# A change to a kernel

A Trainium2 kernel in Tile. Each change is traced through the code before it is run; then its result is given, and at the end why.

## The inputs

From the reference program:

~~~python
D_MODEL = 2048
BATCH = 1
SEQ = 256
DEPTH = 1
CHUNK = 64
Q_BLOCK = 128
ROPE_THETA = 10000.0
NORM_EPS = 1e-6
N_HEADS = 16
N_KV_HEADS = 4
HEAD_DIM = 128
ATTN_WIDTH = N_HEADS * HEAD_DIM
KV_WIDTH = N_KV_HEADS * HEAD_DIM
TOPK_MAX = 256
N_IDX_HEADS = 16
IDX_DIM = 64
SSM_EXPAND = 2
SSM_WIDTH = SSM_EXPAND * D_MODEL
SSM_HEAD_DIM = 64
SSM_HEADS = SSM_WIDTH // SSM_HEAD_DIM
SSM_GROUPS = 8
SSM_STATE = 128
CONV_WIDTH = 4
CONV_CH = SSM_WIDTH + 2 * SSM_GROUPS * SSM_STATE
D_FF = -(-8 * D_MODEL // (3 * 256)) * 256
IN_SIZES = (ATTN_WIDTH, KV_WIDTH, KV_WIDTH, N_IDX_HEADS * IDX_DIM, IDX_DIM, N_IDX_HEADS, SSM_WIDTH, CONV_CH, SSM_HEADS)
IN_COLS = sum(IN_SIZES)
kernel_name = 'hybrid_dsa_ssd_block'
_drawn_inputs = setup_inputs
def setup_inputs(seed: int = 0) -> dict:
    key = jax.random.key(seed)
    ks = jax.random.split(key, 20)
    f32 = jnp.float32
    L = DEPTH
    def nrm(k, shape, fan_in):
        return jax.random.normal(k, shape, f32) * (fan_in ** -0.5)
    def gain(k, shape):
        return 1.0 + 0.02 * jax.random.normal(k, shape, f32)
    dt0 = jnp.exp(jax.random.uniform(ks[8], (L, SSM_HEADS), f32, minval=math.log(1e-3), maxval=math.log(1e-1)))
    return {
        'x': jax.random.normal(ks[0], (BATCH, SEQ, D_MODEL), f32),
        'w_in': nrm(ks[1], (L, D_MODEL, IN_COLS), D_MODEL),
        'w_gate': nrm(ks[2], (L, D_MODEL, 2 * D_MODEL), D_MODEL),
        'w_attn_branch': nrm(ks[3], (L, ATTN_WIDTH, D_MODEL), ATTN_WIDTH),
        'w_ssm_branch': nrm(ks[4], (L, SSM_WIDTH, D_MODEL), SSM_WIDTH),
        'w_out': nrm(ks[5], (L, D_MODEL, D_MODEL), D_MODEL),
        'conv_w': nrm(ks[6], (L, CONV_WIDTH, CONV_CH), CONV_WIDTH),
        'conv_b': 0.02 * jax.random.normal(ks[7], (L, CONV_CH), f32),
        'dt_bias': dt0 + jnp.log(-jnp.expm1(-dt0)),
        'a_log': jnp.log(jax.random.uniform(ks[9], (L, SSM_HEADS), f32, minval=1.0, maxval=16.0)),
        'd_skip': 1.0 + 0.1 * jax.random.normal(ks[10], (L, SSM_HEADS), f32),
        'g_ssm_norm': gain(ks[11], (L, SSM_WIDTH)),
        'g_mix': gain(ks[12], (L, D_MODEL)),
        'g_ffn': gain(ks[13], (L, D_MODEL)),
        'w_ffn_in': nrm(ks[14], (L, D_MODEL, 2 * D_FF), D_MODEL),
        'w_ffn_out': nrm(ks[15], (L, D_FF, D_MODEL), D_FF),
        'g_final': gain(ks[16], (D_MODEL,)),
    }
def setup_inputs(seed=0):
    import zlib
    import numpy as np
    out = dict(_drawn_inputs(seed))
    spreads = {}
    factors = {'conv_b': 3.793, 'g_ssm_norm': 5.338, 'g_ffn': 4.174, 'g_final': 2.904}
    for name, (base, spread) in spreads.items():
        noise = np.random.default_rng([zlib.crc32(name.encode()), seed]).standard_normal(out[name].shape)
        drawn = base * np.exp(spread * noise) if base else spread * noise
        out[name] = __import__('jax').numpy.asarray(drawn.astype(out[name].dtype))
    for name, factor in factors.items():
        out[name] = (out[name] * factor).astype(out[name].dtype)
    return out
~~~

## The kernel

This version passes the check below. Parts that the changes do not touch are left out, as marked.

~~~python
import math
from contextlib import ExitStack, nullcontext
import concourse.bass as bass
import concourse.tile as tile
from concourse import mybir
from concourse._compat import with_exitstack
F32 = mybir.dt.float32
F32R = mybir.dt.float32r
AF = mybir.ActivationFunctionType
ALU = mybir.AluOpType
AX = mybir.AxisListType
P = 128
S = 256
T = S // P
D = 2048
KT = D // P
HD = 128
NH = 16
NKV = 4
NIDX = 16
IDX = 64
TOPK = 64
W_SSM = 4096
GROUPS = 8
SH = 64
HPG = SH // GROUPS
DFF = 5632
NPAIR = DFF // 512
EPS = 1e-6
NEG_VIS = -3.0e38
NEG_SEL = -3.4028e38
NEG_BIAS = -1.0e30
PAIR_GROUPS = ((0, 4, (1, 1, 1, 0)), (4, 8, (1, 1, 1, 0)), (8, 11, None))
QUADS = (1, 1, 1, 0)
MIXES = (
    ((0, 0, 0, 0), ()),
    ((1, 1, 0, 0), ((2, 0), (2, 1), (0, 0), (1, 0), (0, 1), (1, 1), (3, 0), (3, 1))),
    ((1, 1, 1, 0), ((3, 0), (3, 1), (0, 0), (1, 0), (2, 0), (0, 1), (1, 1), (2, 1))),
    ((1, 1, 1, 0), ((3, 0), (3, 1), (0, 1), (0, 0), (1, 0), (2, 0), (1, 1), (2, 1))),
)
START = 4
THREE = (10,)
FOUR = (16,)
NHL = 5
AHEAD = 60
PLAIN = 2
def mix_of(block):
    return MIXES[0 if block < PLAIN else 2 if block in THREE else 3 if block in FOUR else 1]
BANK, FREES, LATER = range(3)
C_GM = 0
C_CW = 16
C_CB = 208
C_GF = 256
C_GS = 272
C_DS = 304
C_N = 336
K_ID = 0
K_TRI = 128
K_T = 256
K_CA = 256
K_SA = 384
K_CI = 512
K_SI = 576
K_V0 = 640
K_V1 = 768
K_N = 1024
@with_exitstack
def hybrid_block(ctx, tc, xt, x, consts, cols, heads, gfin, w_a, w_i, w_m, w_g, w_ab, w_sb, w_o, w_f1, w_f2, out):
    nc = tc.nc
    cp = ctx.enter_context(tc.tile_pool(name="cp", bufs=1))
    wraw = ctx.enter_context(tc.tile_pool(name="wraw", bufs=3))
    whi = ctx.enter_context(tc.tile_pool(name="whi", bufs=NHL))
    wlo = ctx.enter_context(tc.tile_pool(name="wlo", bufs=NHL))
    big = ctx.enter_context(tc.tile_pool(name="big", bufs=11))
    mid = ctx.enter_context(tc.tile_pool(name="mid", bufs=8))
    ev = ctx.enter_context(tc.tile_pool(name="ev", bufs=4))
    sm = ctx.enter_context(tc.tile_pool(name="sm", bufs=2))
    smx_ctx = ctx.enter_context(ExitStack())
    smx = smx_ctx.enter_context(tc.tile_pool(name="smx", bufs=2))
    dp = ctx.enter_context(tc.tile_pool(name="dp", bufs=1, space=bass.MemoryType.DRAM))
    uop = smx_ctx.enter_context(tc.tile_pool(name="uop", bufs=1))
    pctx = ctx.enter_context(ExitStack())
    mm = pctx.enter_context(tc.tile_pool(name="mm", bufs=4, space=bass.MemoryType.PSUM))
    trp = pctx.enter_context(tc.tile_pool(name="trp", bufs=4, space=bass.MemoryType.PSUM))
    uid = [0]
    def nm(s):
        uid[0] += 1
        return f"{s}_{uid[0]}"
    def big_t(shape, dt=F32, name="b"):
        return big.tile(shape, dt, tag="s8", name=nm(name))
    def mid_t(shape, dt=F32, name="m"):
        return mid.tile(shape, dt, tag="s4", name=nm(name))
    def ev_t(shape, name):
        return ev.tile(shape, F32, tag="ev", name=nm(name))
    def tr_t(shape, name="tr"):
        return trp.tile(shape, F32, tag="tr", name=nm(name))
    def sd_t(shape, name="sd"):
        return trp.tile(shape, F32, tag="tr", name=nm(name))
    PRE = 3000
    hi_ops = []
    xt_sb = [big_t([P, 8, S], name="xt") for _ in range(2)]
    def load_xt(k0, k1):
        i = k0 // 8
        nc.sync.dma_start(xt_sb[i][:, k0 % 8 : k0 % 8 + k1 - k0, :], xt[:, k0:k1, :])
    kc = cp.tile([P, K_T], F32, name="kc")
    tabs = mid_t([P, K_N - K_T], name="tabs")
    colp = cp.tile([P, C_N], F32, name="colp")
    headp = cp.tile([SH, 2], F32, name="headp")
    ident = kc[:, K_ID : K_ID + P]
    tri = kc[:, K_TRI : K_TRI + P]
    neg_half = cp.tile([P, T], F32, name="neg_half")
    nc.gpsimd.memset(neg_half, -0.5)
    nc.scalar.activation(cp.tile([P, T], F32, name="early"), neg_half, AF.Copy)
    def ccol(base, i):
        return colp[:, base + i : base + i + 1]
    def rstd_of(ssq, n, name, eng=nc.gpsimd):
        w = ssq.shape[1]
        v = sm.tile([P, w], F32, tag="rv", name=nm("rv"))
        eng.tensor_scalar(v, ssq, 1.0 / n, EPS, ALU.mult, ALU.add)
        r = sm.tile([P, w], F32, tag=name, name=nm(name))
        nc.gpsimd.tensor_tensor(r, v, neg_half[:, :w], ALU.pow)
        q = sm.tile([P, w], F32, tag="rq", name=nm("rq"))
# ... lines 123 to 131 left out
    def hl_tiles():
        return whi.tile([P, 1024], F32R, tag="hi", name=nm("hi")), wlo.tile([P, 1024], F32R, tag="lo", name=nm("lo"))
    def gemm(w, first, N, nk, lhs, before=None, late=0):
        ps = [mm.tile([P, 512], F32, tag="mm", name=nm("mm")) if before is None else tr_t([P, 512], "mm") for _ in range(T)]
        held = []
        def one(t, kt, rh, rl):
            lh, ll = lhs(kt, t)
            o = ps[t][:, :N]
            nc.tensor.matmul(o, lh, rh, start=(kt == 0), stop=False)
            nc.tensor.matmul(o, lh, rl, start=False, stop=False)
            nc.tensor.matmul(o, ll, rh, start=False, stop=(kt == nk - 1))
        kt = 0
        for c in range(nk // 4):
            if before is not None:
                before(c)
            with tc.high_priority(PRE):
                raw = wraw.tile([P, 4, 512], F32, tag="raw", name=nm("raw"))
                rawf = raw.rearrange("p k n -> p (k n)")
                if before is None or c > 0:
                    nc.sync.dma_start(rawf[:, : 4 * N], w[first + c])
                else:
                    for q in range(2):
                        first_load = nc.sync.dma_start(rawf[:, q * N : (q + 1) * N], w[first][:, q * N : (q + 1) * N])
            if before is not None and c == 0:
                with tc.issue_after(first_load.ins):
                    before(0, 1)
                    with tc.high_priority(PRE):
                        nc.sync.dma_start(rawf[:, 2 * N : 4 * N], w[first][:, 2 * N : 4 * N])
            for h in range(2):
                src = rawf[:, 2 * h * N : 2 * (h + 1) * N]
                with tc.high_priority(PRE):
                    if nk - late <= kt < nk - 8:
                        hi, lo = mid_t([P, 1024], F32R, name="hi"), mid_t([P, 1024], F32R, name="lo")
                    else:
                        hi, lo = hl_tiles()
                    step = N if before is not None and kt == 0 else 2 * N
                    for q in range(0, 2 * N, step):
                        o = slice(q, q + step)
                        hi_ops.append(nc.scalar.activation(hi[:, o], src[:, o], AF.Copy))
                        nc.vector.tensor_tensor(lo[:, o], src[:, o], hi[:, o].bitcast(F32), ALU.subtract)
                for k in range(2):
                    rh = hi[:, k * N : (k + 1) * N]
                    rl = lo[:, k * N : (k + 1) * N]
                    for t in range(T):
                        if t > 0 and kt >= nk - late:
                            held.append((t, kt, rh, rl))
                        else:
                            one(t, kt, rh, rl)
                    kt += 1
        for a in held:
            one(*a)
        return ps
    def split(dst_hi, dst_lo, src, g=None):
        if g is None:
            nc.scalar.activation(dst_hi, src, AF.Copy)
            nc.vector.tensor_tensor(dst_lo, src, dst_hi.bitcast(F32), ALU.subtract)
        else:
            nc.scalar.activation(dst_hi, src, AF.Copy, scale=g)
            nc.vector.scalar_tensor_tensor(dst_lo, src, g, dst_hi.bitcast(F32), ALU.mult, ALU.subtract)
    def trans_split(src, dst_hi, dst_lo, gbase=None):
        for h in range(2):
            tp = tr_t([P, 2, S])
            for c in range(2):
                for t in range(T):
                    o = (2 * h + c) * P
                    nc.tensor.transpose(tp[:, c, t * P : (t + 1) * P], src(t, o), ident)
            if gbase is None:
                split(dst_hi[:, 2 * h : 2 * h + 2, :], dst_lo[:, 2 * h : 2 * h + 2, :], tp)
            else:
                for c in range(2):
                    k = 2 * h + c
                    split(dst_hi[:, k, :], dst_lo[:, k, :], tp[:, c, :], colp[:, gbase + k : gbase + k + 1])
    ua = [big_t([P, 2, 8, P], F32R, name="ua") for _ in range(4)]
    def xt_of(k):
        return xt_sb[k // 8][:, k % 8, :]
# ... lines 207 to 219 left out
    def lhs_u(k, t):
        q, j = divmod(k, 4)
        return ua[q][:, 0, 2 * j + t, :], ua[q][:, 1, 2 * j + t, :]
    def lhs_of(hi, lo):
        def f(k, t):
            i, j = divmod(k, 8)
            return hi[i][:, j, t * P : (t + 1) * P], lo[i][:, j, t * P : (t + 1) * P]
        return f
    def lhs_quads(tiles):
        def f(k, t):
            a = tiles[k // 4]
            return a[:, 0, k % 4, t * P : (t + 1) * P], a[:, 1, k % 4, t * P : (t + 1) * P]
        return f
    wzf = smx.tile([P, 512], F32, tag="rtmp", name="wz")[:, :256]
# ... lines 234 to 244 left out
    onec = cp.tile([P, 1], F32, name="onec")
    nc.gpsimd.memset(onec, 1.0)
    rstd = cp.tile([P, T], F32, name="rstd")
    def rs(t):
        return rstd[:, t : t + 1]
    rope = smx.tile([P, 384], F32, tag="rope", bufs=1, name="rope")
    def rope_apply(dst, src, t, nh, half):
# ... lines 252 to 254 left out
        tmp = smx.tile([P, 512], F32, tag="rtmp", name=nm("rtmp"))
# ... lines 256 to 265 left out
        nc.vector.tensor_tensor(tv[:, :, 1, :], sv[:, :, 0, :], sb_, ALU.mult)
        nc.vector.tensor_tensor(dv[:, :, 0, :], dv[:, :, 0, :], tv[:, :, 0, :], ALU.subtract)
        nc.vector.tensor_tensor(dv[:, :, 1, :], dv[:, :, 1, :], tv[:, :, 1, :], ALU.add)
    widx = smx.tile([P, T, NIDX], F32, tag="widx", bufs=1, name="widx")
    dcols = cp.tile([P, 4, SH], F32, name="dcols")
    acum_d = dp.tile([SH, 384], F32, name="acum_d")
    kbd_h = mid_t([P, 2, S], F32R, name="kbdh")
    kbd_l = mid_t([P, 2, S], F32R, name="kbdl")
    isc = [cp.tile([P, P * (t + 1)], F32, name=f"isc{t}") for t in range(T)]
    inits = [tabs[:, K_V0 - K_T : K_V0 - K_T + P], tabs[:, K_V1 - K_T : K_V1 - K_T + S]]
    seen = [False] * T
    def operand_sums(f):
        sub = lambda o, a, b: nc.vector.tensor_tensor(o, a, b, ALU.subtract)
        nc.vector.tensor_tensor(f[:, 4, :], f[:, 1, :], f[:, 3, :], ALU.add)
        sub(f[:, 5, :], f[:, 4, :], f[:, 0, :])
        sub(f[:, 6, :], f[:, 2, :], f[:, 5, :])
        sub(f[:, 7, :], f[:, 0, :], f[:, 1, :])
    us = uop.tile([P, 2, 2, 3, P], F32R, name="us")
    us = [us[:, 0], us[:, 1]]
    uf = []
    for q in range(2):
        f = big_t([P, 8, P], name="uf")
        uf.append(f)
        for k in range(2):
            o = f[:, 2 * k : 2 * k + 2, :].rearrange("p t n -> p (t n)")
            nc.scalar.activation(o, xt_of(4 * q + k), AF.Copy, scale=ccol(C_GM, 4 * q + k))
        operand_sums(f)
        split(us[q][:, 0], us[q][:, 1], f[:, 4:7, :])
    manual = ctx.enter_context(ExitStack())
    manual.enter_context(tc.manual_schedule(engines={mybir.EngineType.PE, mybir.EngineType.Activation}))
    clock, events, count = [0], [], [0]
    sevens, closing = [False], [False]
    def plan_step(job, n):
        n, kind = n if isinstance(n, tuple) else (n, BANK)
        count[0] += 1
        events.append((clock[0] + n, count[0], kind, job))
    def advance(job):
        try:
            plan_step(job, next(job["steps"]))
        except StopIteration:
            job["done"] = True
    def job_of(steps):
        job = {"steps": steps, "done": False}
        advance(job)
        return job
    def finish(job, till=lambda: False):
        while not job["done"] and not till():
            events[:] = [e for e in events if e[3] is not job]
            advance(job)
    def tick(n):
        clock[0] += n
        flush()
        pump()
        fired = False
        for e in sorted(events, key=lambda e: e[:2]):
            if e[0] > clock[0] or e not in events or e[2] != FREES and sevens[0] or e[2] == BANK and (fired or closing[0]):
                continue
            events.remove(e)
            fired = fired or e[2] == BANK
            advance(e[3])
    chunks = []
    def mixed_chunks(w, first, N, mix):
        return [(w, first + 2 * q + part, N, bool(mix[0][q] and part == 0)) for q, part in mix[1]]
    for i in range(2 + GROUPS + 1 + NKV):
        chunks += [(w_m, 8 * i + c, 512, False) for c in range(8)] if i < PLAIN else mixed_chunks(w_m, 8 * i, 512, mix_of(i))
        if i == 2:
            chunks += mixed_chunks(w_i, 0, 384, MIXES[1])
        if 3 <= i <= 2 + GROUPS:
            chunks += [(w_sb, 4 * (i - 3) + c, 512, False) for c in range(4)]
    for i in range(2):
        chunks += mixed_chunks(w_g, 8 * i, 512, mix_of(15 + i))
    ready = {}
    room = [NHL]
    lows = []
    newest = [None]
    def flush():
        for f in lows:
            f()
        lows.clear()
    def feed():
        raws = []
        def load(n):
            w, i, N, _ = chunks[n]
            raw = wraw.tile([P, 4, 512], F32, tag="raw", name=nm("raw")).rearrange("p k n -> p (k n)")
            with tc.high_priority(PRE):
                nc.sync.dma_start(raw[:, : 4 * N], w[i])
            raws.append(raw)
        load(0)
        load(1)
        for n, (w, i, N, seven) in enumerate(chunks):
            raw = raws.pop(0)
            b = ready[n] = {}
            def part(src, *keys):
                w = src.shape[1]
                hi, lo = (v[:, :w] for v in hl_tiles())
                nc.scalar.activation(hi, src, AF.Copy)
                flush()
                def low():
                    newest[0] = nc.vector.tensor_tensor(lo, src, hi.bitcast(F32), ALU.subtract).ins
                lows.append(low)
                u = w // len(keys)
                for j, k in enumerate(keys):
                    b[k] = hi[:, j * u : (j + 1) * u], lo[:, j * u : (j + 1) * u]
            def ask():
                while room[0] == 0:
                    yield
                room[0] -= 1
            tile_of = lambda j, m=1: raw[:, j * N : (j + m) * N]
            if seven:
                yield from ask()
                flush()
                ta, tb = (mid_t([P, 1024], name="ts")[:, : 2 * N] for _ in range(2))
                nc.vector.tensor_tensor(ta, tile_of(2, 2), tile_of(1, 2), ALU.subtract)
                part(tile_of(0, 2), 0, 1)
                if n + 2 < len(chunks):
                    load(n + 2)
                yield from ask()
                part(ta, 4, 5)
                nc.vector.tensor_tensor(tb[:, :N], tile_of(3), ta[:, :N], ALU.subtract)
                nc.vector.tensor_tensor(tb[:, N:], tile_of(0), tb[:, :N], ALU.subtract)
                yield from ask()
                part(tb, 6, 7)
                yield from ask()
                part(tile_of(3), 3)
            else:
                for k in range(2):
                    yield from ask()
                    part(tile_of(2 * k, 2), k)
                    if k == 0 and n + 2 < len(chunks):
                        load(n + 2)
    feeder = feed()
    def pump():
        next(feeder, None)
    at = [0]
    def operand(n, key):
        if key not in ready.get(n, ()):
            pump()
        flush()
        return ready[n][key]
    def give():
        room[0] += 1
        pump()
    def products(ps, left, alloc, a, uses):
        begun = set()
        for c, b in uses:
            if c not in ps:
                ps[c] = alloc(c)
                begun.add(c)
        for x, part in ((a[0], 0), (a[0], 1), (a[1], 0)):
            for c, b in uses:
                left[c] -= 1
                nc.tensor.matmul(ps[c], x, b[part], start=c in begun, stop=left[c] == 0)
                begun.discard(c)
    def plain_chunk(ps, left, alloc, a_of, n, cuts, edge, done=None, close=False):
        steps = [(k, t) for k in range(2) for t in range(T)]
        if edge:
            steps.sort(key=lambda u: u[1])
        for k, t in steps:
            hi, lo = operand(n, k)
            products(ps, left, alloc, a_of(k, t), [((t, i), (hi[:, o : o + m], lo[:, o : o + m])) for i, (o, m) in enumerate(cuts)])
            if t == T - 1:
                give()
            if done is not None and k == 1:
                done(t)
            closing[0] = close and (k, t) >= (0, 1)
            tick(6)
        closing[0] = False
    def bank(n):
        return lambda c: mm.tile([P, 512], F32, tag="mm", name=nm("mm"))[:, :n]
    def plain(nk, N, lhs, done):
        ps = {}
        left = {(t, i): 3 * nk for t in range(T) for i in range(2)}
        for c in range(nk // 2):
            n = at[0]
            at[0] += 1
            first, last = c == 0, c == nk // 2 - 1
            plain_chunk(ps, left, bank(N), lambda k, t: lhs(2 * c + k, t), n, ((0, N), (N, N)), first or last,
                        (lambda t: done(t, ps[t, 0], ps[t, 1])) if last else None)
    last_add = [None]
    third = None
    def mixed(block=None, alloc=ev_t, N=512, scaled=False):
        mix, order = MIXES[1] if block is None else mix_of(block)
        n7 = sum(mix)
        left = {1: 3 * n7, 5: 3 * n7, 6: 3 * n7, 7: 3 * n7, (1, 1): 3 * (KT - 2 * n7)}
        left.update({c: 3 * (KT - n7) for c in ((0, 0), (0, 1), (1, 0))})
        ps, x = {}, {}
        get = lambda c: tr_t([P, 512], f"p{c}")[:, :N] if isinstance(c, int) else bank(N)(c)
        def add(o, i, v):
            last_add[0] = nc.vector.tensor_tensor(x[o], ps[i], x[v], ALU.add).ins
        def done(t):
            for i, o in enumerate(((1, 2), (3, 4))[t]):
                if i == 0 and scaled:
                    last_add[0] = nc.vector.scalar_tensor_tensor(x[o], ps[t, i], rs(t), x[o], ALU.mult, ALU.add).ins
                else:
                    add(o, (t, i), o)
        made = 0
        for j, (q, part) in enumerate(order):
            n = at[0]
            at[0] += 1
            if not (mix[q] and part == 0):
                k0 = 0 if not mix[q] and part == 0 else 4
                last = j == len(order) - 1
                if last and scaled:
                    for t in range(T):
                        nc.scalar.activation(x[2 * t + 1], x[2 * t + 1], AF.Copy, scale=rs(t))
                plain_chunk(ps, left, get, lambda k, t: op_u(q, k0 + 2 * k + t), n, ((0, N), (N, N)), j == 0 or last, done if last else None, j + 1 < len(order) and mix[order[j + 1][0]] and order[j + 1][1] == 0)
                continue
            finish(third if mix[2] else operands)
            sevens[0] = True
            made += 1
            for m, (c, l, r) in enumerate(((1, 0, 1), ((0, 0), 2, 0), (7, 1, 5), (5, 8, 4), (6, 9, 6), ((1, 0), 3, 7), ((0, 1), 12, 3))):
                products(ps, left, get, op_u(q, 13 if l == 1 and q == 2 else l), [(c, operand(n, r))])
                if m % 2 or m == 6:
                    give()
                if made == n7:
                    if c == 1:
                        xa, xb = alloc([P, T, 512], name="xa"), alloc([P, T, 512], name="xb")
                        x.update({1: xa[:, 0, :N], 3: xa[:, 1, :N], 2: xb[:, 0, :N], 4: xb[:, 1, :N]})
                        nc.scalar.activation(x[1], ps[1], AF.Copy)
                    elif c == 6:
                        add(2, 6, 1)
                        add(3, 7, 2)
                        add(4, 5, 3)
                        add(2, 5, 2)
                tick(3)
            sevens[0] = made < n7
        return (x[1], x[3]), (x[2], x[4])
    def index_pairs(tok, npair, h0):
        for pr in range(npair):
            tq = tr_t([P, S])
            for t in range(T):
                nc.tensor.transpose(tq[:, t * P : (t + 1) * P], tok[:, t, pr * P : (pr + 1) * P], ident)
            tmp = mid_t([P, 2, S], F32R, name="qtmp")
            qh, ql = tmp[:, 0, :], tmp[:, 1, :]
            nc.scalar.activation(qh, tq, AF.Copy)
            yield (3, FREES)
            nc.vector.tensor_tensor(ql, tq, qh.bitcast(F32), ALU.subtract)
            yield 15
            for t in range(T):
                n = P * (t + 1)
                dots = sd_t([P, 2, S])
                tt = slice(t * P, (t + 1) * P)
                nc.tensor.matmul(dots[:, :, :n], qh[:, tt], kbd_h[:, :, :n], start=True, stop=False)
                nc.tensor.matmul(dots[:, :, :n], qh[:, tt], kbd_l[:, :, :n], start=False, stop=False)
                nc.tensor.matmul(dots[:, :, :n], ql[:, tt], kbd_h[:, :, :n], start=False, stop=True)
                rl = smx.tile([P, 2, S], F32, tag="rtmp", name=nm("relu"))
                nc.scalar.activation(rl[:, :, :n], dots[:, :, :n], AF.Relu)
# ... lines 513 to 519 left out
    def head_steps():
        raw = big_t([P, T, 400], name="rawa")
        for t in range(T):
            nc.scalar.activation(raw[:, t, :], ps_a[t][:, :400], AF.Copy)
        yield (6, FREES)
        sq2 = sm.tile([P, T, 2], F32, tag="sq2", bufs=1, name="sq2")
        xin = [big_t([P, D], name="xin") for _ in range(T)]
        for t in range(T):
            nc.scalar.dma_start(xin[t], x[t * P : (t + 1) * P, :])
# ... lines 529 to 534 left out
        ssq = sm.tile([P, T], F32, tag="ssq", name="ssq_x")
# ... lines 536 to 542 left out
        yield (3, FREES)
        wk0 = mid_t([P, 1024], name="wk0")
        wk1 = mid_t([P, 1024], name="wk1")
        kdup = wk0[:, 0:256].rearrange("p (t n) -> p t n", t=T)
        dtok = wk0[:, 256:384].rearrange("p (t n) -> p t n", t=T)
# ... lines 548 to 559 left out
        tp = tr_t([P, S])
# ... lines 561 to 593 left out
        tp = tr_t([P, S])
# ... lines 595 to 604 left out
        tp = tr_t([P, 4, SH])
# ... lines 606 to 608 left out
    def operand_steps():
        for q, f in enumerate(uf):
            nc.scalar.activation(ua[q][:, 0, 1, :], f[:, 7, :], AF.Copy)
        yield (6, FREES)
        for q, f in enumerate(uf):
            nc.vector.tensor_tensor(ua[q][:, 1, 1, :], f[:, 7, :], ua[q][:, 0, 1, :].bitcast(F32), ALU.subtract)
    def third_steps():
# ... lines 616 to 629 left out
        yield (6, LATER)
    def op_u(q, i):
        if i < 8:
            return ua[q][:, 0, i, :], ua[q][:, 1, i, :]
        j = {8: 0, 9: 1, 12: 2, 13: 3}[i]
        return us[q][:, 0, j, :], us[q][:, 1, j, :]
    def index_steps(v):
# ... lines 637 to 646 left out
        for t in range(T):
            for r in range(TOPK // 8):
                m8 = sm.tile([P, 8], F32, tag="m8", name=nm("m8"))
# ... lines 650 to 654 left out
    for _ in range(3):
# ... lines 656 to 679 left out
    def convs(v, cb, dst):
        for n in range(2):
            yield 6
            yield from conv_steps(v[n], cb + n, dst[:, 4 * n : 4 * n + 4, :])
    bT = big_t([P, 8, S], name="bT")
    cT = big_t([P, 8, S], name="cT")
    def plain_u():
        xa, xb = ev_t([P, T, 512], name="xa"), ev_t([P, T, 512], name="xb")
        def done(t, *banks):
            for v, p in zip((xa, xb), banks):
                nc.scalar.activation(v[:, t, :], p, AF.Copy, scale=rs(t))
        plain(KT, 512, lhs_u, done)
        return (xa[:, 0, :], xa[:, 1, :]), (xb[:, 0, :], xb[:, 1, :])
    conv_b = job_of(convs(plain_u(), 8, bT))
    v = plain_u()
    operands = job_of(operand_steps())
    finish(conv_b)
    conv_c = job_of(convs(v, 10, cT))
    def paced(v):
        return nc.gpsimd.tensor_copy(sm.tile([P, 1], F32, tag="pace", bufs=1, name=nm("pace")), v[:, 0:1]).ins
    first_e = paced(v[0][0])
    first_x = []
    acc_d = dp.tile([S, D], F32, name="acc_d")
    def decay_steps(g, Es):
        for q in range(2):
            E = big_t([P, 4, 384], name="E")
# ... lines 706 to 715 left out
        cbm = smx.tile([P, 384], F32, tag="cbm", bufs=1, name=nm("cbm"))
# ... lines 717 to 732 left out
    def decay(g):
        Es = []
        decays[g] = Es, job_of(decay_steps(g, Es))
    def ssm_steps(g, xk, z, res):
# ... lines 737 to 778 left out
        yh = mid_t([P, 4, S], F32R, name="yh")
        yl = mid_t([P, 4, S], F32R, name="yl")
# ... lines 781 to 801 left out
        part = smx.tile([P, 512], F32, tag="rtmp", name=nm("ysq"))[:, :S]
# ... lines 803 to 807 left out
        sq = sm.tile([P, T], F32, tag="ssq", name=nm("ssq"))
        nc.vector.tensor_copy(sq, sqp)
        res.append(rstd_of(sq, 512, "rsg"))
    def ssm_out(g, job, res):
        finish(job, lambda: res)
        yh, yl = res[:2]
        for nb in range(0, 4, 2):
            part = big_t([P, T, 1024], name="sums")
            def done(t, *banks):
                finish(job)
                for n, p in enumerate(banks):
                    nc.scalar.activation(part[:, t, n * 512 : (n + 1) * 512], p, AF.Copy, scale=res[2][:, t : t + 1])
                d = acc_d[t * P : (t + 1) * P, nb * 512 : (nb + 2) * 512]
                if g == 0:
                    nc.gpsimd.dma_start(d, part[:, t, :])
                else:
                    nc.gpsimd.dma_start(d, part[:, t, :], accum_op=ALU.add)
# ... lines 825 to 844 left out
    def heads_T(tok, dst):
        for h in range(2):
            tp = tr_t([P, 2, S])
            for c in range(2):
                for t in range(T):
                    o = (2 * h + c) * P
                    nc.tensor.transpose(tp[:, c, t * P : (t + 1) * P], tok[:, t, o : o + P], ident)
            nc.scalar.activation(dst[:, 2 * h : 2 * h + 2, :], tp, AF.Copy)
            yield 6
    vh = big_t([P, 2, T, 512], F32R, name="vh")
    kTt = mid_t([P, 4, S], name="kT")
    def key_steps(k, v):
        kt_ = mid_t([P, T, 512], name="ktok")
        for t in range(T):
            rope_apply(kt_[:, t, :], k[t], t, 4, 64)
            yield (6, FREES)
            nc.scalar.activation(vh[:, 0, t, :], v[t], AF.Copy, scale=rs(t))
            yield (3, FREES)
            nc.vector.scalar_tensor_tensor(vh[:, 1, t, :], v[t], rs(t), vh[:, 0, t, :].bitcast(F32), ALU.mult, ALU.subtract)
            yield (3, FREES)
        yield 6
        yield from heads_T(kt_, kTt)
# ... lines 867 to 871 left out
    acc = [big_t([P, D], name="acc") for _ in range(T)]
    ya_hi = [big_t([P, 8, S], F32R, name="yah") for _ in range(2)]
    ya_lo = [big_t([P, 8, S], F32R, name="yal") for _ in range(2)]
    def attn_steps(j, q, sg):
# ... lines 876 to 884 left out
        for t in range(T):
# ... lines 886 to 898 left out
            mx = sm.tile([P, 4], F32, tag="mx", name=nm("mx"))
            top = nc.vector.tensor_reduce(mx, sc, AX.X, ALU.max, negate=True)
            den = sm.tile([P, 4], F32, tag="den", name=nm("den"))
# ... lines 902 to 914 left out
        def spread(t, s):
            tp = tr_t([P, 512])
            for h in range(4):
                nc.tensor.transpose(tp[:, h * P : (h + 1) * P], scs[t][0][:, h, s * P : (s + 1) * P], ident)
            pT = pTs[t, s] = mid_t([P, 2, 512], F32R, name="pT")
            nc.scalar.activation(pT[:, 0, :], tp, AF.Copy)
            yield (6, FREES)
            nc.vector.tensor_tensor(pT[:, 1, :], tp, pT[:, 0, :].bitcast(F32), ALU.subtract)
        def values(t):
            av = sd_t([P, 4, P], name="av")
            avf = av.rearrange("p h q -> p (h q)")
            jd = slice(j * HD, (j + 1) * HD)
            for s in range(t + 1):
                pT = pTs[t, s]
                nc.tensor.matmul(avf, vh[:, 0, s, jd], pT[:, 0, :], start=(s == 0), stop=False)
                nc.tensor.matmul(avf, vh[:, 0, s, jd], pT[:, 1, :], start=False, stop=False)
                nc.tensor.matmul(avf, vh[:, 1, s, jd], pT[:, 0, :], start=False, stop=(s == t))
            i, o = divmod(4 * j, 8)
            yh, yl = (v[i][:, o : o + 4, t * P : (t + 1) * P] for v in (ya_hi, ya_lo))
            nc.scalar.activation(yh, av, AF.Copy)
            yield (6, FREES)
            nc.vector.tensor_tensor(yl, av, yh.bitcast(F32), ALU.subtract)
        yield from spread(0, 0)
        yield 6
        yield from spread(1, 0)
        yield 6
        yield from spread(1, 1)
        yield 6
        yield from values(0)
        yield 6
        yield from values(1)
        yield (48, LATER)
        for t in range(T):
            a = acc[t][:, j * 512 : (j + 1) * 512]
            with tc.issue_after(top.ins):
                nc.vector.tensor_tensor(a, a, sg[t], ALU.mult)
    def load_acc(j):
        c = slice(j * 512, (j + 1) * 512)
        for t in range(T):
            nc.gpsimd.dma_start(acc[t][:, c], acc_d[t * P : (t + 1) * P, c])
    load_acc(0)
    for j in range(NKV):
        v = mixed(3 + GROUPS + j)
        if j + 1 < NKV:
            with tc.issue_after(paced(v[0][0])):
                load_acc(j + 1)
        attn = job_of(attn_steps(j, *v))
    sga = []
    for nb in range(0, 4, 2):
        gate = mixed(3 + GROUPS + NKV + nb // 2, ev_t if nb == 0 else mid_t)
        if nb == 2:
            finish(attn)
        for v in gate:
            for t in range(T):
                nc.scalar.activation(v[t], v[t], AF.Sigmoid, scale=rs(t))
            sga.append(v)
    manual.close()
    smx_ctx.close()
    xtra = [ctx.enter_context(tc.tile_pool(name="xtra", bufs=1, reuse_waits="tile"))]
    lhs_ya = lhs_of(ya_hi, ya_lo)
    mT = []
    for nb in range(4):
        ps = gemm(w_ab, 4 * nb, 512, KT, lhs_ya)
        sg = sga[nb]
        for t in range(T):
            a = acc[t][:, nb * 512 : (nb + 1) * 512]
            nc.vector.tensor_tensor(sg[t], ps[t], sg[t], ALU.mult)
            nc.vector.tensor_tensor(a, a, sg[t], ALU.add)
        m = big_t([P, 2, 4, S], F32R, name="mT")
        trans_split(lambda t, c: acc[t][:, nb * 512 + c : nb * 512 + c + P], m[:, 0], m[:, 1])
        mT.append(m)
    shifted = [None]
    def quad_steps(q):
        f = big_t([P, 16, P], name="opf")
        for h in range(2):
            tp = tr_t([P, 2, S])
            for c in range(2):
                for t in range(T):
                    o = (4 * q + 2 * h + c) * P
                    nc.tensor.transpose(tp[:, c, t * P : (t + 1) * P], h_sb[t][:, o : o + P], ident)
            for c in range(2):
                k = 2 * h + c
                shifted[0] = nc.scalar.activation(
                    f[:, 2 * k : 2 * k + 2, :], tp[:, c, :].rearrange("p (t n) -> p t n", t=T), AF.Copy, scale=ccol(C_GF, 4 * q + k)
                ).ins
        yield None
        sub = lambda o, a, b: nc.vector.tensor_tensor(o, a, b, ALU.subtract)
        pairs = f[:, 0:8, :].rearrange("p (k t) n -> p k t n", t=T)
        if QUADS[q]:
            nc.vector.tensor_tensor(f[:, 8, :], f[:, 1, :], f[:, 3, :], ALU.add)
            sub(f[:, 9, :], f[:, 8, :], f[:, 0, :])
            sub(f[:, 1, :], f[:, 0, :], f[:, 1, :])
            sub(f[:, 12, :], f[:, 2, :], f[:, 9, :])
            sub(f[:, 10:12, :], pairs[:, 2:4, 0, :], pairs[:, 2:4, 1, :])
        else:
            sub(f[:, 8:12, :], pairs[:, :, 0, :], pairs[:, :, 1, :])
        a = big_t([P, 2, 8, P], F32R, name="opa")
        b = mid_t([P, 2, 4, P], F32R, name="opb")
        split(a[:, 0], a[:, 1], f[:, 0:8, :])
        split(b[:, 0], b[:, 1], f[:, 8:12, :])
        if QUADS[q]:
            split(ext[:, q, 0, :], ext[:, q, 1, :], f[:, 12, :])
        def get(i):
            if i < 8:
                return a[:, 0, i, :], a[:, 1, i, :]
            if i < 12:
                return b[:, 0, i - 8, :], b[:, 1, i - 8, :]
            return ext[:, q, 0, :], ext[:, q, 1, :]
        yield get
    def halves(raw, cuts):
        out = {}
        for i, n in cuts:
            hi, lo = (v[:, : n * 512] for v in hl_tiles())
            src = raw[:, i : i + n, :].rearrange("p k n -> p (k n)")
            nc.scalar.activation(hi, src, AF.Copy)
            low = nc.vector.tensor_tensor(lo, src, hi.bitcast(F32), ALU.subtract)
            out["low"] = low.ins
            for j in range(n):
                out[i + j] = hi[:, j * 512 : (j + 1) * 512], lo[:, j * 512 : (j + 1) * 512]
        return out
    nts = [0]
    def fetch(w, i, seven):
        with tc.high_priority(PRE):
            raw = wraw.tile([P, 4, 512], F32, tag="raw", name=nm("raw"))
            nc.sync.dma_start(raw.rearrange("p k n -> p (k n)"), w[i])
            if not seven:
                return halves(raw, ((0, 2), (2, 2)))
            b = halves(raw, ((0, 2),))
            nts[0] += 1
            ta = mid_t([P, 2, 512], name="ta")
            tb = mid_t([P, 2, 512], name="tb") if nts[0] % 2 else xtra[0].tile([P, 2, 512], F32, tag="tb", name=nm("tb"))
            nc.vector.tensor_tensor(ta, raw[:, 2:4, :], raw[:, 1:3, :], ALU.subtract)
            nc.vector.tensor_tensor(tb[:, 0, :], raw[:, 3, :], ta[:, 0, :], ALU.subtract)
            b["last"] = nc.vector.tensor_tensor(tb[:, 1, :], raw[:, 0, :], tb[:, 0, :], ALU.subtract)
            for base, t in ((6, tb), (4, ta)):
                for j, v in halves(t, ((0, 2),)).items():
# ... lines 1051 to 1053 left out
            return b
    lhs_m = lhs_quads(mT)
    h_sb = [big_t([P, D], name="h") for _ in range(T)]
    ops = []
    ext = mid_t([P, 4, 2, P], F32R, name="opx")
    sq4 = sm.tile([P, T, 4], F32, tag="sq4", name="sq4_h")
    for nb in range(4):
        xr = ev_t([P, T, 512], "xr")
        for t in range(T):
            nc.gpsimd.dma_start(xr[:, t, :], x[t * P : (t + 1) * P, nb * 512 : (nb + 1) * 512])
        ps = gemm(w_o, 4 * nb, 512, KT, lhs_m)
# ... lines 1065 to 1079 left out
    ssq2 = sm.tile([P, T], F32, tag="ssq", name="ssq_h")
    nc.vector.tensor_reduce(ssq2, sq4, AX.X, ALU.add)
    rstd2 = cp.tile([P, T], F32, name="rstd2")
    nc.vector.tensor_copy(rstd2, rstd_of(ssq2, D, "rs0"))
    pctx.close()
    mm = ctx.enter_context(tc.tile_pool(name="mmf", bufs=7, space=bass.MemoryType.PSUM, reuse_waits="tile"))
    trp = ctx.enter_context(tc.tile_pool(name="trf", bufs=1, space=bass.MemoryType.PSUM, reuse_waits="tile"))
    sq5 = sm.tile([P, T, 5], F32, tag="sq5", bufs=1, name="sq5")
    def block7(w, first, quads, get, ahead=None, after=None):
        n7 = sum(quads)
        n1 = 4 * len(quads) - 2 * n7
        left = {i: 3 * n7 for i in (1, 6, 7)}
# ... lines 1092 to 1094 left out
        ps = {}
        def prod(i, a, b):
            start = i not in ps
            if start:
                ps[i] = tr_t([P, 512], "p8") if i == 8 else mm.tile([P, 512], F32, tag="mm", name=nm(f"p{i}"))
            with tc.issue_after(after) if i == 8 and start else nullcontext():
                for j, (x, y) in enumerate(((a[0], b[0]), (a[0], b[1]), (a[1], b[0]))):
                    left[i] -= 1
                    nc.tensor.matmul(ps[i], x, y, start=start and j == 0, stop=left[i] == 0)
        order = [(q, part) for q in range(len(quads)) for part in range(2)]
# ... lines 1105 to 1132 left out
    def act_ops(src, seven, ext):
        a = big_t([P, 2, 8, P], F32R, name="act")
        f = xtra[0].tile([P, 7, P], F32, tag="f", name=nm("actf")) if seven else None
        for h in range(2):
# ... lines 1137 to 1152 left out
            else:
                split(a[:, 0, 4 * h : 4 * h + 4, :], a[:, 1, 4 * h : 4 * h + 4, :], tv)
        def get(i):
            if i < 8:
                return a[:, 0, i, :], a[:, 1, i, :]
            j = {8: 0, 9: 1, 12: 2}[i]
            for (eh, el), o, n in ext:
                if o <= j < o + n:
                    return eh[:, j - o, :], el[:, j - o, :]
        return get, a, ins.ins
    def pair(p, seven, ext):
        ps = block7(w_f1, 8 * p, QUADS, lambda q, i: ops[q](i), ahead if p == 0 else None)
# ... lines 1165 to 1167 left out
        add = lambda o, i, b: nc.vector.tensor_tensor(o, ps[i], b, ALU.add)
# ... lines 1169 to 1181 left out
        return act_ops(lambda t, o: (x2, x3)[t][:, o : o + P], seven, ext)
    def down7(first, quads, gets, after):
        for b in range(2):
            ps = block7(w_f2, first + 2 * len(quads) * b, quads, lambda q, i: gets[q](i), None, after)
# ... lines 1186 to 1188 left out
            def to_h(t, n, v):
                hv = h_sb[t][:, (2 * b + n) * 512 : (2 * b + n + 1) * 512]
                nc.vector.tensor_tensor(hv, hv, v, ALU.add)
# ... lines 1192 to 1206 left out
    for p0, p1, quads in PAIR_GROUPS:
        end = p1 == NPAIR
        acts = []
        if quads is not None:
            exb = big_t([P, 2, 8, P], F32R, name="actx")
            exs = xtra[0].tile([P, 2, 1, P], F32R, tag="ax", name=nm("actx"))
# ... lines 1213 to 1229 left out
        def lhs_a(k, t):
            return acts[k // 4][0](2 * (k % 4) + t)
        for nb in range(4):
# ... lines 1233 to 1244 left out
    for t in range(T):
        ssq3 = sm.tile([P, 1], F32, tag="ssq3", name=nm("ssq3"))
        nc.vector.tensor_reduce(ssq3, sq5[:, t, :], AX.X, ALU.add)
        r3 = rstd_of(ssq3, D, "rs3", nc.vector)
        for nb in range(4):
            a = hg[t][:, nb * 512 : (nb + 1) * 512]
            if t == 0 or nb == 1:
                nc.scalar.activation(a, a, AF.Copy, scale=r3)
            else:
                nc.vector.tensor_scalar_mul(a, a, r3)
            (nc.sync, nc.scalar)[nb % 2].dma_start(out[t * P : (t + 1) * P, nb * 512 : (nb + 1) * 512], a)
def _layout(inp):
    import numpy as np
    def f(name):
        return np.asarray(inp[name])
    def pack(w, cols, k0=0, k1=None):
        b = w[k0:k1, cols[0] : cols[1]]
        n = cols[1] - cols[0]
        c = b.shape[0] // 512
        return b.reshape(c, 4, 128, n).transpose(0, 2, 1, 3).reshape(c, 128, 4 * n)
    x = f("x")[0]
    w_in = f("w_in")[0]
    wg, wab, wsb, wo = f("w_gate")[0], f("w_attn_branch")[0], f("w_ssm_branch")[0], f("w_out")[0]
    wf1, wf2 = f("w_ffn_in")[0], f("w_ffn_out")[0]
    a = {}
    a["xt"] = np.ascontiguousarray(x.reshape(S, KT, P).transpose(2, 1, 0))
    a["x"] = np.ascontiguousarray(x)
    tok = np.arange(S, dtype=np.float32)
# ... lines 1273 to 1285 left out
    a["consts"] = cst
    a["cols"] = np.ascontiguousarray(np.concatenate([
        f("g_mix")[0].reshape(KT, P).T, f("conv_w")[0].reshape(4 * 48, P).T, f("conv_b")[0].reshape(48, P).T,
        f("g_ffn")[0].reshape(KT, P).T, f("g_ssm_norm")[0].reshape(32, P).T,
        np.repeat(f("d_skip")[0], 64).reshape(32, P).T], axis=1))
    a["heads"] = np.ascontiguousarray(np.stack([f("dt_bias")[0], f("a_log")[0]], axis=1))
    a["gfin"] = np.ascontiguousarray(f("g_final"))
    def pack2(n0, n1):
        b = np.concatenate([n0, n1], axis=1)
        n = b.shape[1]
        return b.reshape(-1, 2, 128, n).transpose(0, 2, 1, 3).reshape(-1, 128, 2 * n)
    def blocks(w, k0=0, k1=None):
        return np.concatenate([pack2(w[k0:k1, s : s + 512], w[k0:k1, s + 512 : s + 1024]) for s in range(0, D, 1024)])
    def pack7(n0, n1, quads):
        t = []
        for q, seven in enumerate(quads):
            r = [(n0[k * 128 : (k + 1) * 128], n1[k * 128 : (k + 1) * 128]) for k in range(4 * q, 4 * q + 4)]
            t.append(np.concatenate([r[1][0], r[0][0], r[0][1], r[1][1]] if seven else [*r[0], *r[1]], axis=1))
            t.append(np.concatenate([*r[2], *r[3]], axis=1))
        return np.stack(t)
    wa = np.concatenate([w_in[:, 3840:4176], w_in[:, 14416:14480]], axis=1)
    a["w_a"] = np.ascontiguousarray(pack(wa, (0, 400)))
    a["w_i"] = pack7(w_in[:, 3072:3456], w_in[:, 3456:3840], MIXES[1][0])
    u_cols = lambda s: w_in[:, s : s + 512]
    pairs = [(u_cols(12368), u_cols(12880)), (u_cols(13392), u_cols(13904))]
    pairs += [(u_cols(8272 + 512 * g), u_cols(4176 + 512 * g)) for g in range(GROUPS)]
    pairs += [(u_cols(2048), u_cols(2560))]
    pairs += [(u_cols(512 * j), wg[:, 2048 + 512 * j : 2560 + 512 * j]) for j in range(NKV)]
    a["w_m"] = np.concatenate([pack7(*p, mix_of(i)[0]) for i, p in enumerate(pairs)])
    a["w_g"] = np.concatenate([pack7(wg[:, b : b + 512], wg[:, b + 512 : b + 1024], mix_of(15 + i)[0]) for i, b in enumerate(range(0, D, 1024))])
    a["w_ab"] = np.concatenate([pack(wab, (s, s + 512)) for s in range(0, D, 512)])
    a["w_sb"] = np.concatenate([blocks(wsb, 512 * g, 512 * (g + 1)) for g in range(GROUPS)])
    a["w_o"] = np.concatenate([pack(wo, (s, s + 512)) for s in range(0, D, 512)])
    a["w_f1"] = np.concatenate([
        pack7(wf1[:, 512 * p : 512 * (p + 1)], wf1[:, DFF + 512 * p : DFF + 512 * (p + 1)], QUADS) for p in range(NPAIR)])
    a["w_f2"] = np.concatenate([
        pack7(wf2[512 * p0 : 512 * p1, b : b + 512], wf2[512 * p0 : 512 * p1, b + 512 : b + 1024], quads)
        for p0, p1, quads in PAIR_GROUPS if quads is not None for b in range(0, D, 1024)
    ] + [pack(wf2, (s, s + 512), 512 * PAIR_GROUPS[-1][0], DFF) for s in range(0, D, 512)])
    return a
def kernel(**inputs):
    import numpy as _np
    import concourse.bacc as _bacc
    import concourse.tile as _tile
    from concourse import mybir as _mybir
    from concourse.bass_utils import run_bass_kernel_spmd as _run
    nc = _bacc.Bacc("TRN2", target_bir_lowering=False, num_devices=1, dynamic_dma_scratch_size=4096)
    arrays, args = {}, []
    for name, a in _layout(inputs).items():
        arrays[f"in_{name}_dram"] = a
        args.append(nc.dram_tensor(f"in_{name}_dram", a.shape, _mybir.dt.from_np(a.dtype), kind="ExternalInput").ap())
    args.append(nc.dram_tensor("out_0_dram", (S, D), _mybir.dt.float32, kind="ExternalOutput").ap())
    with _tile.TileContext(nc, schedule_with_timeline_sim=True) as tc:
        hybrid_block(tc, *args)
    r = _run(nc, [arrays], core_ids=[0])
    return _np.asarray(r.results[0]["out_0_dram"]).reshape(1, S, D)
~~~

## The check

Each version is built for the chip and then run in the instruction-level simulator with its race detector on. The run must end, and the outputs must be finite and agree with the reference within bounds. A version can fail by a data race, a semaphore race, a deadlock, NaN or inf, wrong values, a read of memory that it has not written, or a refusal by the build. The simulator fills memory that was never written with NaN and refuses most reads of bytes that still belong to an earlier tile. Tile gives a tile its slot at its first write; tiles of one tag take their slots in the order in which the code first writes them, while other ready work may be reordered; a deadlock over slots is found when the kernel is built.

## Change 1, to the kernel above

~~~diff
--- before.py
+++ after.py
@@ -38,6 +38,11 @@
     ((1, 1, 1, 0), ((3, 0), (3, 1), (0, 0), (1, 0), (2, 0), (0, 1), (1, 1), (2, 1))),
     ((1, 1, 1, 0), ((3, 0), (3, 1), (0, 1), (0, 0), (1, 0), (2, 0), (1, 1), (2, 1))),
 )
+BRANCH = (
+    ((1,1,0,0), ((2, 0), (2, 1), (0, 0), (1, 0), (0, 1), (1, 1), (3, 0), (3, 1))),
+    ((1,1,1,1), ((0, 1), (0, 0), (1, 0), (1, 1), (2, 0), (3, 0), (2, 1), (3, 1))),
+)
+PACE = (12, 6, 12, 6)
 START = 4
 THREE = (10,)
 FOUR = (16,)
@@ -334,6 +339,8 @@
             chunks += [(w_sb, 4 * (i - 3) + c, 512, False) for c in range(4)]
     for i in range(2):
         chunks += mixed_chunks(w_g, 8 * i, 512, mix_of(15 + i))
+    for i in range(2):
+        chunks += mixed_chunks(w_ab, 8 * i, 512, BRANCH[i])
     ready = {}
     room = [NHL]
     lows = []
@@ -443,8 +450,9 @@
                         (lambda t: done(t, ps[t, 0], ps[t, 1])) if last else None)
     last_add = [None]
     third = None
-    def mixed(block=None, alloc=ev_t, N=512, scaled=False):
-        mix, order = MIXES[1] if block is None else mix_of(block)
+    def mixed(block=None, alloc=ev_t, N=512, scaled=False, plan=None, op=None, sums=None):
+        mix, order = plan or (MIXES[1] if block is None else mix_of(block))
+        op = op or op_u
         n7 = sum(mix)
         left = {1: 3 * n7, 5: 3 * n7, 6: 3 * n7, 7: 3 * n7, (1, 1): 3 * (KT - 2 * n7)}
         left.update({c: 3 * (KT - n7) for c in ((0, 0), (0, 1), (1, 0))})
@@ -468,13 +476,13 @@
                 if last and scaled:
                     for t in range(T):
                         nc.scalar.activation(x[2 * t + 1], x[2 * t + 1], AF.Copy, scale=rs(t))
-                plain_chunk(ps, left, get, lambda k, t: op_u(q, k0 + 2 * k + t), n, ((0, N), (N, N)), j == 0 or last, done if last else None, j + 1 < len(order) and mix[order[j + 1][0]] and order[j + 1][1] == 0)
+                plain_chunk(ps, left, get, lambda k, t: op(q, k0 + 2 * k + t), n, ((0, N), (N, N)), j == 0 or last, done if last else None, j + 1 < len(order) and mix[order[j + 1][0]] and order[j + 1][1] == 0)
                 continue
-            finish(third if mix[2] else operands)
+            finish(sums or (third if mix[2] else operands))
             sevens[0] = True
             made += 1
             for m, (c, l, r) in enumerate(((1, 0, 1), ((0, 0), 2, 0), (7, 1, 5), (5, 8, 4), (6, 9, 6), ((1, 0), 3, 7), ((0, 1), 12, 3))):
-                products(ps, left, get, op_u(q, 13 if l == 1 and q == 2 else l), [(c, operand(n, r))])
+                products(ps, left, get, op(q, 13 if op is op_u and l == 1 and q == 2 else l), [(c, operand(n, r))])
                 if m % 2 or m == 6:
                     give()
                 if made == n7:
@@ -968,26 +976,83 @@
             for t in range(T):
                 nc.scalar.activation(v[t], v[t], AF.Sigmoid, scale=rs(t))
             sga.append(v)
+    uy = {}
+    def branch_sums(quads):
+        for q in quads:
+            f = mid_t([P, 8, P], name="yf")
+            i, o = divmod(4 * q, 8)
+            yh, yl = (v[i][:, o : o + 2, :].rearrange("p k n -> p (k n)") for v in (ya_hi, ya_lo))
+            nc.vector.tensor_tensor(f[:, 0:4, :].rearrange("p k n -> p (k n)"), yh.bitcast(F32), yl.bitcast(F32), ALU.add)
+            operand_sums(f)
+            u = mid_t([P, 2, 4, P], F32R, name="uy")
+            uy[q] = u
+            yield (3, FREES)
+            nc.scalar.activation(u[:, 0], f[:, 4:8, :], AF.Copy)
+            yield (3, FREES)
+            nc.vector.tensor_tensor(u[:, 1], f[:, 4:8, :], u[:, 0].bitcast(F32), ALU.subtract)
+            yield (3, FREES)
+    def branch_op(plan):
+        def op(q, i):
+            j = {8: 0, 9: 1, 12: 2, 1: 3}.get(i)
+            if plan[0][q] and j is not None:
+                return uy[q][:, 0, j, :], uy[q][:, 1, j, :]
+            k, t = divmod(i, T)
+            k += 4 * q
+            v = (x[k // 8][:, k % 8, t * P : (t + 1) * P] for x in (ya_hi, ya_lo))
+            return tuple(v)
+        return op
+    mT = []
+    def gated(nb, v, t):
+        sg = sga[nb]
+        a = acc[t][:, nb * 512 : (nb + 1) * 512]
+        nc.vector.tensor_tensor(sg[t], v[t], sg[t], ALU.mult)
+        nc.vector.tensor_tensor(a, a, sg[t], ALU.add)
+    def branch_out():
+        m = big_t([P, 2, 4, S], F32R, name="mT")
+        mT.append(m)
+        return m
+    def turned(nb, m, h):
+        tp = tr_t([P, 2, S])
+        for c in range(2):
+            for t in range(T):
+                o = nb * 512 + (2 * h + c) * P
+                nc.tensor.transpose(tp[:, c, t * P : (t + 1) * P], acc[t][:, o : o + P], ident)
+        nc.scalar.activation(m[:, 0, 2 * h : 2 * h + 2, :], tp, AF.Copy)
+        yield (3, FREES)
+        nc.vector.tensor_tensor(m[:, 1, 2 * h : 2 * h + 2, :], tp, m[:, 0, 2 * h : 2 * h + 2, :].bitcast(F32), ALU.subtract)
+    def branch_steps(nb, v):
+        yield PACE[2]
+        for i in range(2):
+            for t in range(T):
+                with tc.issue_after(newest[0]):
+                    gated(nb + i, v[i], t)
+                yield PACE[3]
+            m = branch_out()
+            yield PACE[0]
+            for h in range(2):
+                yield from turned(nb + i, m, h)
+                yield PACE[1]
+    for i, plan in enumerate(BRANCH):
+        sums = job_of(branch_sums([q for q in range(4) if plan[0][q] and q not in uy]))
+        v = mixed(plan=plan, op=branch_op(plan), sums=sums)
+        if i == 0:
+            turn = job_of(branch_steps(0, v))
+    finish(turn)
     manual.close()
     smx_ctx.close()
     xtra = [ctx.enter_context(tc.tile_pool(name="xtra", bufs=1, reuse_waits="tile"))]
-    lhs_ya = lhs_of(ya_hi, ya_lo)
-    mT = []
-    for nb in range(4):
-        ps = gemm(w_ab, 4 * nb, 512, KT, lhs_ya)
-        sg = sga[nb]
-        for t in range(T):
-            a = acc[t][:, nb * 512 : (nb + 1) * 512]
-            nc.vector.tensor_tensor(sg[t], ps[t], sg[t], ALU.mult)
-            nc.vector.tensor_tensor(a, a, sg[t], ALU.add)
-        m = big_t([P, 2, 4, S], F32R, name="mT")
-        trans_split(lambda t, c: acc[t][:, nb * 512 + c : nb * 512 + c + P], m[:, 0], m[:, 1])
-        mT.append(m)
+    for i in range(2):
+        for t in range(T):
+            gated(2 + i, v[i], t)
+        m = branch_out()
+        trans_split(lambda t, c: acc[t][:, (2 + i) * 512 + c : (2 + i) * 512 + c + P], m[:, 0], m[:, 1])
     shifted = [None]
     def quad_steps(q):
         f = big_t([P, 16, P], name="opf")
-        for h in range(2):
-            tp = tr_t([P, 2, S])
+        tps = [tr_t([P, 2, S]) for _ in range(2)]
+        if q == 3:
+            tps.reverse()
+        for h, tp in enumerate(tps):
             for c in range(2):
                 for t in range(T):
                     o = (4 * q + 2 * h + c) * P
@@ -1313,7 +1378,7 @@
     pairs += [(u_cols(512 * j), wg[:, 2048 + 512 * j : 2560 + 512 * j]) for j in range(NKV)]
     a["w_m"] = np.concatenate([pack7(*p, mix_of(i)[0]) for i, p in enumerate(pairs)])
     a["w_g"] = np.concatenate([pack7(wg[:, b : b + 512], wg[:, b + 512 : b + 1024], mix_of(15 + i)[0]) for i, b in enumerate(range(0, D, 1024))])
-    a["w_ab"] = np.concatenate([pack(wab, (s, s + 512)) for s in range(0, D, 512)])
+    a["w_ab"] = np.concatenate([pack7(wab[:, b : b + 512], wab[:, b + 512 : b + 1024], BRANCH[i][0]) for i, b in enumerate(range(0, D, 1024))])
     a["w_sb"] = np.concatenate([blocks(wsb, 512 * g, 512 * (g + 1)) for g in range(GROUPS)])
     a["w_o"] = np.concatenate([pack(wo, (s, s + 512)) for s in range(0, D, 512)])
     a["w_f1"] = np.concatenate([
~~~

### Trace

1. The diff by hunk.
 - `BRANCH` gives two plans for the attention-branch GEMM and `PACE` gives delays.
 - `chunks` gains 16 `w_ab` chunks.
 - `mixed` takes `plan`, `op` and `sums`; operand lookups go through `op`.
 - The `w_ab` `gemm` loop goes. New are `branch_sums` (tag s4, `mid`), `branch_op`, `gated`, `turned` and `branch_steps`. Two `mixed` calls run before `manual.close()`, with default `alloc=ev_t` (tag ev, 4 slots). Then `gated(2 + i)` and `trans_split` run.
 - `quad_steps` makes both tr tiles up front and reverses them for q 3.
 - `_layout` packs `w_ab` with `pack7`.

2. Packing against chunks. `blocks` of `wab[:, b : b + 512]` and `wab[:, b + 512 : b + 1024]` with `BRANCH[i][0]` give 8 rows per plan, so `8 * i` in `mixed_chunks` is right. Each row is [128, 2048], matching `raw[:, : 4 * N]`. A seven row holds r1n0, r0n0, r0n1, r1n1, as for the other blocks.

3. Does `left` balance for four sevens? n7 = 4: `(1, 1)` is 3*(16-8) = 24, and four part-1 chunks give 4*2*3 = 24. `(0, 0)` is 3*12 = 36: 24 plain plus 4*3 from sevens. Bank 1 is 12, four sevens of 3; 5, 6 and 7 likewise. The counts balance.

4. Operands. `operand_sums` on f[0:4] = (k0t0, k0t1, k1t0, k1t1) writes rows 4 to 7. `u` holds rows 4..7 at j 0..3, and `branch_op` maps 8, 9, 12 and 1 to 0, 1, 2 and 3. Row 7 is f0 - f1, which is what `ua` index 1 holds after `operand_steps`. For plain parts, i = 2k + t with `k0` 4 gives kt 4q+2 and 4q+3; i 0, 2 and 3 give k0t0, k1t0 and k1t1. `finish(sums or ...)` forces `uy` to be written before the first seven reads it. SBUF operands are F32R read by PE, as before.

5. s4 slots. The nb 2 gate takes two `mid` tiles held until `gated(2)` and `gated(3)`; four `uy` make six; one `yf` or one `ta`/`tb` pair comes and goes, reaching eight. With sums finished before the sevens the pair and `yf` need not be live together. No overflow is shown here.

6. tr tiles in `quad_steps`. A slot is taken at the first write, and h 0 writes first whichever list entry it is, so the reversal changes only which handle is written first. This closes.

7. ev slots: who holds them when the second `mixed` wants its tiles? The nb 0 gate uses `ev_t`: two tiles, kept as `sga[0]` and `sga[1]`. The first branch `mixed` uses `ev_t`: two tiles, its `v`. That is 4 of `bufs=4`. The last readers of all four are in `gated(0)` and `gated(1)`, emitted only by `turn = job_of(branch_steps(0, v))`. The second `mixed` makes a fifth and a sixth.

8. When does `turn` emit? `job_of` runs it to `yield PACE[2]`, a BANK event at c0 + 12. Plan 1 has order (0,1), (0,0), (1,0), (1,1), (2,0), (3,0), (2,1), (3,1).
 - Chunk (0,1): `edge` sorts the steps to (0,0), (1,0), (0,1), (1,1). `close` is true since (0,0) comes next and is a seven. Step (0,0) leaves `closing` False, and `tick(6)` puts the clock at c0 + 6: not due. Step (1,0) >= (0,1), so `closing[0]` is True, and it stays so for the other steps; the BANK event is skipped at c0 + 12, 18 and 24.
 - Chunk (0,0): `finish(sums)` advances that job only; then `sevens[0] = True`. In `tick`, `e[2] != FREES and sevens[0]` skips the event.
 - After each seven, `sevens[0] = made < n7` stays True for made 1, 2 and 3, so (1,0), the plain (1,1) and (2,0) skip it too.
 - Chunk (3,0): made = 4. At m = 0, c == 1, `xa` and `xb` are made, and `nc.scalar.activation(x[1], ps[1], AF.Copy)` is the first write of `xa`. `sevens` is cleared only after m = 6.

 So no `gated` instruction is emitted before that ACT write; the first comes in a tick of chunk (2,1).

9. Can the later `gated` run ahead and free the slot? `gated` runs on VectorE, outside `manual_schedule(engines={PE, Activation})`, and its inputs are ready, so by data alone it could. But it is traced under `with tc.issue_after(newest[0])`, which places it behind that VectorE subtract.

10. Which subtract is it? `NHL` = 5 hi/lo pairs. At (3,0), m = 0, that chunk's four parts take four of them, so at most one part of (2,1) can already be split. The other part of (2,1) and both of (3,1) need `give()` calls at m = 1, 3 and 5, after m = 0. Each `part` emits `nc.scalar.activation(hi, src, AF.Copy)` and then its `low`. By the time `turn` advances, the gives and pumps have replaced `newest[0]` with the low of one of those parts, and it reads a `hi` whose activation stands later in the code than the copy into `x[1]`. ACT order is manual, so that activation stays behind the copy.

11. The cycle. The copy into `x[1]` needs an ev slot. A slot frees only after both `gated(0)` steps read `v[0]` and `sga[0]`, or both `gated(1)` steps read `v[1]` and `sga[1]`. These sit behind `newest[0]`, whose `hi` comes from an ACT instruction behind the copy. No ordering of the free engines breaks it.

12. Other places: `finish(turn)` before the final `gated(2 + i)` orders `acc` and `mT`. `lhs_m` needs mT in order 0..3: the first two are appended in `turn`, the rest afterwards. Nothing there fails earlier.

13. Weighing: the maths and layout hold. The ev-slot cycle holds on every schedule, since steps 8 and 10 fix the positions from printed lines. It is met at build, before any value is computed. Forecast: deadlock over the ev slots.

Verdict before the run: it deadlocks (chance of passing: 9 in 100).

### Result

The version deadlocked.

~~~text
DeadlockException: Deadlock detected!
Tile xa_1903_9862 (needed by I-9864, InstActivation from kernel.py::492) is waiting for a slot of tag 'ev' of pool 'ev' (bufs=4); all of that tag's slots are held by xa_1659_8682, xa_1816_9447, xb_1660_8683, xb_1817_9448.
Tile raw_1934_10076 (needed by I-10077, InstDMACopy from kernel.py::156) is waiting for a slot of tag 'raw' of pool 'wraw' (bufs=3); all of that tag's slots are held by raw_1883_9761, raw_1894_9817, raw_1929_10042.
If the tiles on a line above must be live at the same time, raise bufs= for their tag or give some of them another tag.
  line 1403, in kernel: with _tile.TileContext(nc, schedule_with_timeline_sim=True) as tc:
~~~

## Trying a fix

Steps 7 to 11 found this fault: the waiting `xa_1903` is the second branch `mixed` tile, and the four `ev` holders are `sga[0]`, `sga[1]` and the first branch's pair. `raw_1934` waits behind it. That second pair needs slots of another tag, here `s4`.

~~~diff
--- before.py
+++ after.py
@@ -1035,5 +1035,5 @@
     for i, plan in enumerate(BRANCH):
         sums = job_of(branch_sums([q for q in range(4) if plan[0][q] and q not in uy]))
-        v = mixed(plan=plan, op=branch_op(plan), sums=sums)
+        v = mixed(plan=plan, op=branch_op(plan), sums=sums, alloc=ev_t if i == 0 else mid_t)
         if i == 0:
             turn = job_of(branch_steps(0, v))
~~~

The copy into `x[1]` no longer waits for `gated`. The new risk is `s4` with 8 slots: at chunk (3,0) the second gate pair, `uy[3]`, `ta` and `tb` make five, and the new pair makes seven, since `uy[0]` to `uy[2]` have had their last products. No later seven follows in the feeder. Left-out lines and a fault hidden behind the build stop remain the doubt, but a pass is likely. Chance of passing: 84 in 100.

The patched version passed the check.

The pass confirms that moving the second branch pair to `s4` removes the wait, and that eight `s4` slots suffice in the built schedule; the patched version was not run on a chip. The patch cures the fault and keeps both plans, `PACE` and the overlap of `turn` with the second `mixed`. It gives up two `s4` slots until `gated(2 + i)` has read them. Another tag is not the only possible mend: the message also offers a higher `bufs=` for `ev`, and emitting the `gated` work earlier would act on the same cycle. The higher `bufs=` was not run.

## Why change 1 failed

The rule comes from the code and the message: a write that waits for a slot must not precede, on a manually ordered engine, an instruction that the slot's release depends on.

Before the change, the `w_ab` loop took its results straight from PSUM and claimed no `ev` tile. Only the first gate's pair was held there, and the next claim, `xr`, stood in the code after the last reads of that pair.

On a chip. The build stops while the instructions are being ordered, so no program exists and nothing reaches a chip.

The trace in hindsight. Steps 7 to 11 decided it, and they hold on a recount, step 8 above all. With `NHL` at 5, the four parts of (3, 0) leave room for one of (2, 1), so the later parts follow the gives at m = 1, 3 and 5, after the copy at m = 0.

The message settles the tag, the four holders and the waiting activation. It does not name the `newest[0]` edge; step 10 derives that closing link from the printed code.

The stopped build left step 5's slot count for `s4` and step 6's reversed `tr` handles open. The patched version passed with the reversal in place and with two more tiles in `s4`. Step 2 names `blocks` where the diff calls `pack7`; its count of eight rows per plan holds. Step 5 is loose on one point: the feeder can make the `ta`/`tb` pair of the first seven before `finish(sums)`, so `yf` may share the slots with it for a time. No deciding step rested on left-out lines.

To carry over. When paced jobs release the slots of a tag that a later call claims, run the pacing gates (`closing`, `sevens`) by hand for the new chunk order. Where the releasing work is emitted after the claiming write, follow its data and its `issue_after` edge. The cycle closes if they lead to an instruction that stands behind that write on a manually ordered engine. If they do, emit the releasing work earlier, or give the claim a tag with slots to spare at that point.
